# A change to a kernel

A Trainium2 kernel in raw Bass. Each change is traced through the code before it is run; then its result is given, and at the end why.

## The inputs

From the reference program:

~~~python
D_MODEL = 2048
BATCH = 1
SEQ = 256
DEPTH = 1
GRID_W = 64
CTX_LEN = 256
HA = 8
DK_A = 128
DV_A = 128
WK_A = HA * DK_A
WA = HA * DV_A
CHUNK_A = 64
POOL_WINDOWS = (2, 4, 8, 16)
N_POOL = 4
POOL_GW = 256
WB = N_POOL * POOL_GW
HQ = 8
HKV = 2
GQ = HQ // HKV
HD = 128
WC = HQ * HD
WINDOW = 128
BLOCK_Q = 128
ROPE_THETA = 10000.0
N_BRANCH = 3
BRANCH_W = 1024
D_FF = 4 * D_MODEL
N_ADA = 6
LN_EPS = 1e-5
RMS_EPS = 1e-6
ALPHA = (2.0 * DEPTH) ** 0.25
BETA = (8.0 * DEPTH) ** -0.25
COL_AQ = 0
COL_AI = COL_AQ + WK_A
COL_AG = COL_AI + WA
COL_AFF = COL_AG + WA
COL_AFB = COL_AFF + WK_A
COL_B = COL_AFB + WK_A
COL_CQ = COL_B + WB
COL_CK = COL_CQ + WC
COL_CV = COL_CK + HKV * HD
COL_GATE = COL_CV + HKV * HD
N_COLS = COL_GATE + N_BRANCH * D_MODEL
kernel_name = 'hybrid_dit_hgrn2_pool_swa_trunk'
_drawn_inputs = setup_inputs
def setup_inputs(seed: int = 0) -> dict:
    key = jax.random.key(seed)
    ks = jax.random.split(key, 20)
    def nrm(k, shape, s):
        return jax.random.normal(k, shape, jnp.float32) * s
    return {
        'x': nrm(ks[0], (BATCH, SEQ, D_MODEL), 1.0),
        'c': nrm(ks[1], (BATCH, D_MODEL), 1.0),
        'ctx': nrm(ks[2], (BATCH, CTX_LEN, D_MODEL), 1.0),
        'c_ctx': nrm(ks[3], (D_MODEL,), 1.0),
        'w_ada': nrm(ks[4], (DEPTH, D_MODEL, N_ADA * D_MODEL), 0.3 * D_MODEL ** -0.5),
        'b_ada': nrm(ks[5], (DEPTH, N_ADA * D_MODEL), 0.02),
        'w_in': nrm(ks[6], (DEPTH, D_MODEL, N_COLS), D_MODEL ** -0.5),
        'hgrn_lb': nrm(ks[7], (DEPTH, 2, WK_A), 0.1),
        'hgrn_norm': 1.0 + nrm(ks[8], (DEPTH, WA), 0.1),
        'pool_w': nrm(ks[9], (DEPTH, N_POOL, POOL_GW, POOL_GW), POOL_GW ** -0.5),
        'pool_scale': 1.0 + nrm(ks[10], (DEPTH, WB), 0.1),
        'attn_sink': nrm(ks[11], (DEPTH, HQ), 0.5),
        'w_branch': nrm(ks[12], (DEPTH, N_BRANCH, BRANCH_W, D_MODEL), BRANCH_W ** -0.5),
        'w_out': nrm(ks[13], (DEPTH, D_MODEL, D_MODEL), BETA * D_MODEL ** -0.5),
        'ln1_g': 1.0 + nrm(ks[14], (DEPTH, D_MODEL), 0.1),
        'ln1_b': nrm(ks[15], (DEPTH, D_MODEL), 0.02),
        'w_ff1': nrm(ks[16], (DEPTH, D_MODEL, D_FF), D_MODEL ** -0.5),
        'w_ff2': nrm(ks[17], (DEPTH, D_FF, D_MODEL), BETA * D_FF ** -0.5),
        'ln2_g': 1.0 + nrm(ks[18], (DEPTH, D_MODEL), 0.1),
        'ln2_b': nrm(ks[19], (DEPTH, D_MODEL), 0.02),
    }
def setup_inputs(seed=0):
    import zlib
    import numpy as np
    out = dict(_drawn_inputs(seed))
    spreads = {}
    factors = {'ctx': 8.0,
     'c_ctx': 8.0,
     'b_ada': 3.76,
     'hgrn_norm': 23.758,
     'pool_scale': 8.0,
     'attn_sink': 8.0,
     'ln1_b': 2.745,
     'ln2_b': 2.931}
    for name, (base, spread) in spreads.items():
        noise = np.random.default_rng([zlib.crc32(name.encode()), seed]).standard_normal(out[name].shape)
        drawn = base * np.exp(spread * noise) if base else spread * noise
        out[name] = jnp.asarray(drawn.astype(out[name].dtype))
    for name, factor in factors.items():
        out[name] = (out[name] * factor).astype(out[name].dtype)
    return out
~~~

## The kernel

This version passes the check below. Parts that the changes do not touch are left out, as marked.

~~~python
from contextlib import ExitStack
import numpy as np
import concourse.bass as bass
from concourse import mybir
F32 = mybir.dt.float32
F32R = mybir.dt.float32r
U8 = mybir.dt.uint8
ALU = mybir.AluOpType
ACT = mybir.ActivationFunctionType
AX = mybir.AxisListType.X
P = 128
D = 2048
T = 256
C = 256
KT = D // P
PW = 512
CK = 4
HEADS = 8
HD = 128
# ... lines 20 to 39 left out
class Stream:
# ... lines 41 to 43 left out
        self.split_order, self.halves = [], {}
        self.ring = RAW + EXTRA
        self.slots, self.uses, self.holder = [], [], []
    def add(self, kind, name, n, src, index, halves=2):
        self.place[name, n] = at = len(self.order)
        slot = at % self.ring
        before = [m for m in range(at) if self.slots[m] == slot]
        self.slots.append(slot)
        self.uses.append(len(before) + 1)
        self.holder.append(before[-1] if before else None)
        self.nth[name, n] = self.count[kind]
        self.count[kind] += 1
        self.order.append((kind, name, n, src, index))
        if kind == "s":
            self.split_order.append((name, n))
            first = sum(count for _, count in self.halves.values())
            self.halves[name, n] = (first, halves)
# ... lines 61 to 68 left out
    def split(self, name, n):
        return sum(self.halves[name, n])
# ... lines 71 to 85 left out
    for kt in range(KT):
# ... lines 87 to 90 left out
        if kt in (1, 5, 9, 14):
# ... lines 92 to 130 left out
ST = stream()
class Panels:
# ... lines 133 to 136 left out
        self.last, self.base, self.before, self.own = {}, {}, {}, {}
    def together(self, banks, order, who):
        for at, (name, n, h) in enumerate(order):
# ... lines 140 to 146 left out
        for name, own in banks.items():
# ... lines 148 to 152 left out
    def add(self, name, first, chunks, banks, who):
        for n in range(first, first + chunks):
            for h in range(2):
                if n == first + chunks - 1 and h == 1:
                    self.base[name, first] = self.blocks
                    self.blocks += len(banks)
                    self.last[ST.half(name, n, h)] = ("blk_done", self.blocks)
                else:
                    self.used += 1
                    self.last[ST.half(name, n, h)] = ("w_used", self.used)
        self.before[name, first] = [self.bank.get(b) for b in banks]
        self.own[name, first] = self.emptied[who]
        for b in banks:
            self.emptied[who] += 1
            self.bank[b] = (who, self.emptied[who])
SIDE = ("side 0", "side 1", "side 2", "side 3")
def panels():
    pn = Panels()
    four = (0, 1, 2, 3)
# ... lines 172 to 175 left out
        if step >= KEY_LAG and (step - KEY_LAG) % 4 == 3:
            order.append(("keys", (step - KEY_LAG) // 4, 0))
    pn.together({"vals": four, "keys": ("side 2", "side 3")}, order, "A")
    pn.add("vals", 4, 4, four, "A")
# ... lines 180 to 190 stand in the diff
            pn.add("gates", 24 * j + 6 * pp + 4, 2, (2, 3), "V")
    for i in range(4):
        pn.add("out", 4 * i, 4, (0, 1) if i % 2 == 0 else (2, 3), "V")
    for f in range(4):
        for i in range(4):
            pn.add("mlp", 32 * f + 4 * i, 4, (four, SIDE)[i % 2], "V")
        for i in range(4):
            pn.add("mlp", 32 * f + 16 + 4 * i, 4, (0, 1) if i % 2 == 0 else (2, 3), "V")
    return pn
PN = panels()
def build(nc, vecs, cst, rcnt, masks, xT, xtok, rows, w_ad1, w_ada, w_in, w_ck, w_cv, pool_w, w_br, w_out, w_f1, w_f2, outT):
    weights_of = {"w_ad1": w_ad1, "w_ada": w_ada, "w_in": w_in, "w_ck": w_ck, "w_cv": w_cv, "w_br": w_br, "w_out": w_out,
                  "w_f1": w_f1, "w_f2": w_f2}
    with ExitStack() as ctx:
        KB = 1024
# ... lines 206 to 208 left out
        def at(name, shape, off, dt=F32):
            return nc.alloc_sbuf_tensor_at(name, shape, dt, offset=base + int(off))
        slots = [at(f"raw{n}", [P, CK, PW], off * KB)
                 for n, off in enumerate((0, 8, 16, 24, 160, 168, 184, 208))]
        whi = at("whi", [P, 4, 2, PW], 32 * KB, F32R)
        wlo = at("wlo", [P, 4, 2, PW], 48 * KB, F32R)
        whi_end = at("whi_end", [P, 4, 2, PW], 128 * KB, F32R)
        wlo_end = at("wlo_end", [P, 4, 2, PW], 144 * KB, F32R)
        HALVES = ST.split(*ST.split_order[-1])
# ... lines 218 to 242 left out
        q_t = ctx_half("q_t", 0, HEADS)
        ya = ctx_half("ya", 8, HEADS)
        cq = ctx_half("cq", 24, HEADS)
        xb = ctx_half("xb", 16, HEADS)
# ... lines 247 to 284 left out
        ks = at("ks", [P, 2, T], 160 * KB)
        pin = at("pin", [P, 2, 272], 168 * KB)
        win = [at("win0", [P, 2, 272], 168 * KB + 2304), at("win1", [P, 2, 272], 168 * KB + 4608)]
        pd = at("pd", [P, HEADS, T], 176 * KB)
# ... lines 289 to 294 stand in the diff
        asum_hi = at("asum_hi", [P, PW], 216 * KB + 4 * K_COS, F32R)
        onesR = at("onesR", [P, P], 216 * KB + 4480, F32R)
        sg = at("sg", [P, 2, PW], 212 * KB)
        sq = at("sq", [P, 4, T], 212 * KB)
# ... lines 299 to 310 left out
        both = at("both", [P, 2, 2], 216 * KB + 5952)
        col = at("col", [P, 2, 8], 216 * KB + 6080)
        ones = at("ones", [P, P], 222 * KB)
        main = ctx.enter_context(nc.psum_tensor("main", [P, 4, 512], F32))
        side = ctx.enter_context(nc.psum_tensor("side", [P, 4, 512], F32))
        ADA_PS = 448
        def sem(name):
            return ctx.enter_context(nc.semaphore(name))
# ... lines 319 to 321 left out
        ended = {"w_used": sem("w_used"), "blk_done": sem("blk_done")}
        w_used, blk_done = ended["w_used"], ended["blk_done"]
        freed = {"A": sem("freed_by_act"), "V": sem("freed_by_dve")}
        (vec_in, mods_in, cst_in, mask_in, pool_ld, ax_ld, g1_ld, ln_ld, g2_ld, stored, silu_sig, silu_in, silu_hi, am_out, am_used,
# ... lines 326 to 338 stand in the diff
        def level_blocks(t, h):
            return t.rearrange("p e (n a h) -> p (e n) a h", a=2, h=h)
        def keys_of(unit):
            return slice(384, 512) if unit % 2 == 0 else slice(256, 384)
        def heads_of(it, b):
            first = (it % 2) * PW + HD * b
            return slice(first, first + HD)
        def cols(n):
            return slice(PW * n, PW * (n + 1))
# ... lines 348 to 355 left out
        def _(sp):
            for n, (kind, name, k, src, index) in enumerate(ST.order):
# ... lines 358 to 361 left out
                if ST.holder[n] is not None:
# ... lines 363 to 365 left out
                    elif was == "s":
                        sp.wait_ge(lo_made, ST.split(old, o))
# ... lines 368 to 380 left out
            for q in (1, 3):
                sp.wait_ge(y_out, q + 1)
                sp.dma_start(outT[0, :, cols(q)], res[:, 0, cols(q)]).then_inc(stored, 16)
            for n, q in enumerate((3, 2)):
                sp.wait_ge(row_out, n + 1)
                sp.dma_start(outT[1, :, cols(q)], res[:, 1, cols(q)]).then_inc(stored, 16)
            sp.wait_ge(y_out, 5)
            sp.dma_start(outT[1, :, cols(0)], res[:, 1, cols(0)]).then_inc(stored, 16)
        @block.scalar
        def _(act):
            A = nc.scalar.activation
            drain = nc.scalar.drain
            def split(name, n, halves=None):
                slot = ST.slot(name, n)
                act.wait_ge(raw_full[slot], ST.full(name, n))
                for h in halves or ST.halves_of(name, n):
                    q = ST.half(name, n, h)
                    if half_before(q):
                        which, count = half_before(q)
                        act.wait_ge(ended[which], count)
                    nc.scalar.copy(half_at(q)[0], slots[slot][:, 2 * h:2 * h + 2]).then_inc(hi_made, 1)
# ... lines 402 to 404 left out
            def blk(name, first, b):
                act.wait_ge(blk_done, PN.base[name, first] + b + 1)
# ... lines 407 to 409 left out
            A(sm[:].rearrange("p v k -> p (v k)"), vv[:, V_C:V_C + 2 * KT], ACT.Sigmoid).then_inc(silu_sig, 1)
            act.wait_ge(silu_in, 1)
            act.wait_ge(cleared, 1)
            nc.scalar.copy(sR[:, :, 0:2], sm[:].rearrange("p v k -> p k v")).then_inc(silu_hi, 1)
            def sums_out(n):
# ... lines 415 to 417 left out
                nc.scalar.copy(am[:, n % 2, 0:256], side[:, 1, 256 * (n % 2):256 * (n % 2) + 256]).then_inc(am_out, 1)
# ... lines 419 to 425 left out
            for kt in range(KT):
                sums_out(kt)
                modulated(kt)
                if kt == 0:
                    act.wait_ge(vals_in, 16)
                    nc.scalar.copy(whi[:, 0], slots[ST.slot("vals", 0)][:, 0:2]).then_inc(hi_made, 1)
# ... lines 432 to 440 left out
            def values_out(t):
                for b in range(4):
                    blk("vals", 4 * t, b)
                    nc.scalar.copy((vc, vl)[b // 2][:, b % 2, PW * t:PW * (t + 1)],
                                   main[:, b]).then_inc(freed["A"], 1)
            split("vals", 4)
            values_out(0)
            for b in range(2):
                blk("keys", 0, b)
                nc.scalar.copy(ak[:, b], side[:, 2 + b]).then_inc(freed["A"], 1)
# ... lines 451 to 455 left out
            for b in range(2):
                blk("cv", 0, b)
                nc.scalar.copy(av[:, 2 * b:2 * b + 2].rearrange("p a n -> p (a n)"),
                               main[:, 2 + b]).then_inc(freed["A"], 1)
            def key_copy(it):
                act.wait_ge(key_tr, it + 1)
                nc.scalar.copy(kcT[:], side[:, 0:2].rearrange("p a b -> p (a b)")).then_inc(key_cp, 1)
            def state_copy(it):
                act.wait_ge(st_ps, it + 1)
                nc.scalar.copy(st[:, 4 * it:4 * it + 4].rearrange("p a b -> p (a b)"), side[:, 2]).then_inc(st_cp, 1)
            def gate_log(it, b):
                L = zLs[b % 2]
                drain()
                A(L[:], z4[:, b], ACT.Abs)
                drain()
                A(L[:], L[:], ACT.Exp, scale=-1.0)
                drain()
                A(L[:], L[:], ACT.Ln, bias=1.0).then_inc(z_log, 1)
            def gate_keys(it, b):
                act.wait_ge(z_arg, it * 4 + b + 1)
                A(kctx[:, b], zLs[b % 2][:, 0:C], ACT.Exp).then_inc(key_in, 1)
            act.wait_ge(cleared, 2)
            nc.scalar.preload_act_table_set("natural_log_exp_and_others")
            for it in range(4):
# ... lines 480 to 489 left out
                for b in range(4):
                    if b == 3 and it:
                        gate_keys(it - 1, 3)
                    if b in (0, 3):
# ... lines 494 to 499 stand in the diff
                    key_copy(2)
                if k == 2:
                    state_copy(2)
                if 1 <= k < 5:
                    gate_keys(3, k - 1)
# ... lines 505 to 517 stand in the diff
                A(o_r[i], side[:, 0:2].rearrange("p a (c b) -> p (a c) b", b=T), ACT.Ln, scale=4.0 / HD,
                  bias=4.0 * RMS_EPS)
                drain()
                A(o_r[i], o_r[i], ACT.Exp, scale=-0.5).then_inc(o_rs, 1)
                nc.scalar.preload_act_table_set("exp_and_others")
            def level_scores(i, k):
# ... lines 524 to 526 left out
                for tile in range(2):
                    half = 1 - tile if LEVELS[k] == 128 else tile
                    last = nc.scalar.copy(pT[:, tile, :, half * P:(half + 1) * P],
                                          side[:, 2 * (k % 2) + tile].rearrange("p (e t) -> p e t", e=4))
                last.then_inc(lv_cp, 1)
# ... lines 532 to 537 stand in the diff
                nc.scalar.copy(ks[64:128, 0], ak[0:64, h, C:]).then_inc(at_sw, 1)
            nc.scalar.preload_act_table_set("exp_and_others")
            for i in range(2):
                for k in range(12):
                    split_after("mix", 12 * i + k)
# ... lines 543 to 555 stand in the diff
                        act.wait_ge(lv_arg, i * 9 + k + 1)
                        t = lv[k % 2][:].rearrange("p a e t -> p (a e t)")
                        A(t, t, ACT.Exp).then_inc(lv_exp, 1)
                    if k == 9:
                        act.wait_ge(lv_sc, i * 9 + 8)
                        A(lv[1][:, 0], lf[:, 4 * i:4 * i + 4], ACT.Exp)
                        A(lv[1][:, 1], lf[:, 4 * i + 8:4 * i + 12], ACT.Exp).then_inc(o_exp, 1)
# ... lines 563 to 568 stand in the diff
                nc.scalar.copy(yR[j % 2][:, :, 0], (ya, xb, cq)[j]).then_inc(y_hi, 1)
            def sum_high(n):
                act.wait_ge(at_rot, 2)
                act.wait_ge(ada_used, n * 4 + 4)
                if n > 8:
                    act.wait_ge(asum_ps, n)
                nc.scalar.copy(asum_hi[:], asum[:]).then_inc(sum_hi, 1)
            def gate_out(j, pp):
                first = 24 * j + 6 * pp
                for t in range(2):
                    blk("gates", first, t)
                    A(sg[:, t], main[:, t], ACT.Tanh, scale=0.5).then_inc(freed["A"], 1)
            def attended(h, e):
                act.wait_ge(at_o, h * 4 + e + 1)
                nc.scalar.copy(cq[:, h * 4 + e], side[:, 3, 0:T]).then_inc(at_y, 1)
            def attend(h, k):
                u, odd = divmod(k - ATTEND - 2, 2)
                if not odd and 0 <= u < 8:
                    act.wait_ge(at_max, h * 8 + u + 1)
                    c = col[:, u % 2]
                    A(pr[:, u % 2], side[:, u % 2], ACT.Exp, bias=c[:, 2:3], scale=SCALE, accum_out=c[:, 3:4])
                    sink = h * 4 + (V_SINK + u // 2)
                    A(c[:, 4:5], vv[:, sink:sink + 1], ACT.Exp, bias=c[:, 2:3]).then_inc(at_exp, 1)
                u, odd = divmod(k - ATTEND - 4, 2)
                if not odd and 0 <= u < 8:
                    act.wait_ge(at_tr, h * 8 + u + 1)
                    nc.scalar.copy(prT[:, (u // 2) % 2, :, (u % 2) * P:(u % 2 + 1) * P],
# ... lines 596 to 599 left out
            def pools_out():
                for b in range(8):
                    act.wait_ge(pool_ps, b // 2 * 2 + 2 if b < 6 else b + 1)
                    A(xb[:, b], side[:, (b % 7) // 2, (b % 7) % 2 * T:(b % 7) % 2 * T + T], ACT.Identity,
                      scale=vv[:, V_PSC + b:V_PSC + b + 1]).then_inc(pool_y, 1)
# ... lines 605 to 631 left out
            def merged_hi(pp):
                act.wait_ge(m_tr, pp + 1)
                src = side[:, 2 * (pp % 2):2 * (pp % 2) + 2].rearrange("p a (c b) -> p (a c) b", b=T)
                nc.scalar.mul(mR[:, 4 * pp:4 * pp + 4, 0], src, 0.5).then_inc(m_hi, 1)
            for pp in range(4):
                for k in range(6):
# ... lines 638 to 644 left out
                    if pp < 2 and k == 4:
                        act.wait_ge(ax_ld, 16)
                        nc.scalar.mul(ax[:, pp], ax[:, pp], ALPHA).then_inc(ax_in, 1)
            nc.scalar.preload_act_table_set("natural_log_exp_and_others")
            for n in range(15):
                split_after("out", n)
                if n == 0:
                    act.wait_ge(blk_done, PN.base["gates", 70] + 2)
# ... lines 653 to 655 left out
            def inverse_std(n, t):
                act.wait_ge(var_in, 2 * n + t + 1)
                A(rs[:, t:t + 1], mv[:, t, 1:2], ACT.Ln, bias=LN_EPS)
                drain()
                A(rs[:, t:t + 1], rs[:, t:t + 1], ACT.Exp, scale=-0.5).then_inc(rs_out, 1)
            inverse_std(0, 0)
            act.wait_ge(nm_out, 1)
# ... lines 663 to 666 left out
            def h2_high(q, own, nth):
                act.wait_ge(h2_tr, nth + 1)
                if q >= 2:
                    act.wait_ge(h2_lo, 2 * q + 2)
# ... lines 671 to 676 left out
                affine(h2[:, 4 * q + 1, 0], 1).then_inc(h2_hi, 1)
# ... lines 678 to 680 left out
                affine(h4[:, q % 2, 3], 3).then_inc(h2_hi, 1)
            def hidden_in(f, i):
                if f or i:
                    act.wait_ge(hid_lo, 4 * f + i)
                for b in range(4):
                    blk("mlp", 32 * f + 4 * i, b)
                    nc.scalar.copy(sq[:, b], (main, side)[i % 2][:, b, 0:T]).then_inc(hid_in, 1)
            def hidden_high(f, i):
                act.wait_ge(hid_pos, 4 * f + i + 1)
                A(hid[:, 4 * i:4 * i + 4, 0], sq[:], ACT.Square).then_inc(hid_hi, 1)
# ... lines 691 to 702 left out
            for f in range(4):
                for n in range(32):
# ... lines 705 to 712 left out
                    if f == 1 and n == 1:
                        act.wait_ge(x1_done, 1)
# ... lines 715 to 717 left out
            act.wait_ge(y_out, 1)
            act.dma_start(outT[0, :, cols(0)], res[:, 0, cols(0)]).then_inc(stored, 16)
            act.wait_ge(y_out, 3)
            act.dma_start(outT[0, :, cols(2)], res[:, 0, cols(2)]).then_inc(stored, 16)
            inverse_std(1, 1)
            for n, q in enumerate((3, 2, 1)):
                act.wait_ge(scaled, n + 1)
                nc.scalar.copy(res[:, 1, cols(q)], side[:, q]).then_inc(row_out, 1)
            act.wait_ge(row_out, 3)
# ... lines 727 to 729 left out
        def _(pool):
            nc.gpsimd.memset(sR[:].rearrange("p k n -> p (k n)"), 0.0).then_inc(cleared, 1)
            pool.wait_ge(mask_in, 16)
            nc.gpsimd.tensor_copy(mk[:], mk_in[:]).then_inc(cleared, 1)
            TT = nc.gpsimd.tensor_tensor
# ... lines 735 to 741 left out
            def level_args(i, k):
                h = LEVELS[k]
                t = lv[k % 2]
                if h == 0:
                    for n in range(2):
                        own = slice(4 * i + 8 * n, 4 * i + 8 * n + 4)
# ... lines 748 to 790 left out
            def merge(j, pp):
                for t in range(2):
                    drain()
                    pool.wait_ge(freed["V"], PN.own["gates", 24 * j + 6 * pp + 4] + t + 1)
# ... lines 795 to 798 left out
            for n in range(4):
# ... lines 800 to 802 left out
                src, lo, hi = pin, 0, 272
                for step in range(n + 1):
# ... lines 805 to 807 left out
                    lo, hi = lo + left, hi - right
# ... lines 809 to 825 left out
            for n in range(16):
                pool.wait_ge(hid_hi, n + 1)
                TT(sq[:], sq[:], sq[:], ALU.mult)
                drain()
                own = slice(n % 4 * 4, n % 4 * 4 + 4)
                TT(hid[:, own, 1], sq[:], hid[:, own, 0].bitcast(F32), ALU.subtract).then_inc(hid_lo, 1)
        @block.vector
        def _(dve):
            TT, TS, STT = nc.vector.tensor_tensor, nc.vector.tensor_scalar, nc.vector.scalar_tensor_tensor
            drain = nc.vector.drain
            def split(name, n, halves=None):
                slot = ST.slot(name, n)
                for h in halves or ST.halves_of(name, n):
                    q = ST.half(name, n, h)
                    dve.wait_ge(hi_made, q + 1)
                    TT(half_at(q)[1], slots[slot][:, 2 * h:2 * h + 2], half_at(q)[0].bitcast(F32),
                       ALU.subtract).then_inc(lo_made, 1)
# ... lines 843 to 845 left out
            def blk(name, first, b):
                dve.wait_ge(blk_done, PN.base[name, first] + b + 1)
# ... lines 848 to 860 left out
            def sum_low(n):
                dve.wait_ge(sum_hi, n - 7)
                TT(asum_lo[:], asum[:], asum_hi[:].bitcast(F32), ALU.subtract).then_inc(sum_lo, 1)
# ... lines 864 to 909 left out
            def gate_block(it, b, backward):
# ... lines 911 to 915 left out
                STT(zm[:], z, 0.0, L[:], ALU.max, ALU.add)
                STT(z, z, 0.0, L[:], ALU.min, ALU.subtract)
# ... lines 918 to 936 left out
            for it in range(4):
                for k in range(4):
                    split_after("forget", 4 * it + k)
                    for _ in range(1 if it else 2):
                        ada_sum(done)
# ... lines 942 to 954 stand in the diff
                if LEVELS[k]:
                    TT(t[:, 0], t[:, 0], q_t[:, 4 * i:4 * i + 4], ALU.mult).then_inc(lv_op, 1)
                else:
                    TT(t[:, 1], t[:, 0], t[:, 1], ALU.add).then_inc(lv_op, 1)
# ... lines 959 to 969 left out
            def outputs(i):
# ... lines 971 to 973 left out
                for e in range(4):
                    last = STT(ya[:, i * 4 + e], o_r[i][:, e], vv[:, i * 4 + (V_NORM + e):i * 4 + (V_NORM + e + 1)],
                               ya[:, i * 4 + e], ALU.mult, ALU.mult)
                last.then_inc(y_done, 1)
            for i in range(2):
                for k in range(12):
                    if 1 <= k < 10:
                        level_operands(i, k - 1)
                    split_after("mix", 12 * i + k)
                    if i == k == 0:
                        dve.wait_ge(asum_ps, 8)
                        dve.wait_ge(cleared, 2)
# ... lines 986 to 989 left out
                    if k == 10:
                        dve.wait_ge(o_exp, i + 1)
                        q4 = q_t[:, 4 * i:4 * i + 4]
                        TT(lv[1][:, 0], lv[1][:, 0], q4, ALU.mult)
                        TT(lv[1][:, 1], lv[1][:, 1], q4, ALU.mult).then_inc(o_op, 1)
# ... lines 995 to 1009 stand in the diff
            nc.vector.tensor_copy(onesR[:], ones[:])
            STT(shift[:], sc2, 1.0, l1b, ALU.add, ALU.mult)
            drain()
            TT(sh2, sh2, shift[:], ALU.add)
            STT(sc2, sc2, 1.0, l1g, ALU.add, ALU.mult)
            def branch_low(j):
                dve.wait_ge(y_hi, j + 1)
                TT(yR[j % 2][:, :, 1], (ya, xb, cq)[j], yR[j % 2][:, :, 0].bitcast(F32),
                   ALU.subtract).then_inc(y_lo, 1)
            def branch_out(j, pp):
                first = 24 * j + 6 * pp + 4
                for t in range(2):
                    dve.wait_ge(freed["A"], PN.own["gates", first - 4] + t + 1)
                    blk("gates", first, t)
                    if j == 0:
                        STT(m_t[:, t, cols(pp)], sg[:, t], 1.0, main[:, 2 + t], ALU.add,
                            ALU.mult).then_inc(freed["V"], 1)
                    else:
# ... lines 1028 to 1030 left out
                        STT(gz[:, 2 * t:2 * t + 2], as_rows(sg[:, t]), 1.0, as_rows(main[:, 2 + t]),
                            ALU.add, ALU.mult).then_inc(freed["V"], 1)
# ... lines 1033 to 1074 left out
            def merged_lo(pp):
                dve.wait_ge(m_hi, pp + 1)
                src = side[:, 2 * (pp % 2):2 * (pp % 2) + 2].rearrange("p a (c b) -> p (a c) b", b=T)
                STT(mR[:, 4 * pp:4 * pp + 4, 1], src, 0.5, mR[:, 4 * pp:4 * pp + 4, 0].bitcast(F32),
                    ALU.mult, ALU.subtract).then_inc(m_lo, 1)
# ... lines 1080 to 1095 left out
            def out_rows(i, t):
                blk("out", 4 * i, t)
                out = res[:, t, cols(i)]
                TT(out.rearrange("p (a b) -> p a b", b=C), as_rows(main[:, 2 * (i % 2) + t]), in_rows(g1b, i),
                   ALU.mult).then_inc(freed["V"], 1)
# ... lines 1101 to 1104 left out
                if i == 3:
                    drain()
                    nc.vector.bn_aggr(mv[:, t], stat[:, t].rearrange("p a b -> p (a b)")).then_inc(var_in, 1)
            for n in range(15):
                split_after("out", n)
                if n == 0:
                    merged_lo(3)
                    dve.wait_ge(ax_in, 2)
# ... lines 1113 to 1119 left out
            dve.wait_ge(rs_out, 1)
            TS(nm[:, 0:1], mv[:, 0, 0:1], -1.0, rs[:, 0:1], ALU.mult, ALU.mult).then_inc(nm_out, 1)
            def h2_low(q, own, nth):
                src = side[:, 2 * (q % 2):2 * (q % 2) + 2].rearrange("p a (c b) -> p (a c) b", b=T)
                dve.wait_ge(h2_hi, 2 * nth + 1)
# ... lines 1125 to 1130 left out
                for h in range(2):
                    if h:
                        dve.wait_ge(h2_hi, 2 * nth + 2)
                    two = slice(4 * q + 2 * h, 4 * q + 2 * h + 2)
                    TT(h2[:, two, 1, own], h4[:, q % 2, 2 * h:2 * h + 2, own], h2[:, two, 0, own].bitcast(F32),
                       ALU.subtract).then_inc(h2_lo, 1)
            def hidden_out(f, i):
                for b in range(4):
                    dve.wait_ge(hid_in, 16 * f + 4 * i + b + 1)
                    TT(sq[:, b], sq[:, b], (main, side)[i % 2][:, b, T:2 * T], ALU.add).then_inc(freed["V"], 1)
                drain()
                nc.vector.tensor_scalar_max(sq[:], sq[:], 0.0).then_inc(hid_pos, 1)
            def ff_out(f, i, t):
                blk("mlp", 32 * f + 16 + 4 * i, t)
                src, out = main[:, 2 * (i % 2) + t], acc[:, t, cols(i)]
                if f == 0:
                    nc.vector.tensor_copy(out, src).then_inc(freed["V"], 1)
                elif f < 3:
                    TT(out, out, src, ALU.add).then_inc(freed["V"], 1)
                else:
                    out = res[:, t, cols(i)]
                    TT(out, src, g2b[:, cols(i)], ALU.mult).then_inc(freed["V"], 1)
            def ff_rows(i, t):
# ... lines 1154 to 1158 left out
                if i == 3:
                    drain()
                    nc.vector.bn_aggr(mv[:, t], stat[:, t].rearrange("p a b -> p (a b)")).then_inc(var_in, 1)
            def last_rows(t):
                dve.wait_ge(rs_out, 3)
                for q in range(4):
# ... lines 1165 to 1168 left out
                    STT(out, out, rs[:, t:t + 1], lnb[:, cols(q)], ALU.mult, ALU.add).then_inc(y_out, 1)
            def residual_rows(t, i):
# ... lines 1171 to 1177 left out
                if t == 1 and i == 3:
                    last.then_inc(x1_done, 1)
# ... lines 1180 to 1189 left out
            dve.wait_ge(rs_out, 2)
# ... lines 1191 to 1234 left out
            def centre(q):
                out = res[:, 1, cols(q)]
                return STT(out, out, mv[:, 1, 0:1], lng[:, cols(q)], ALU.subtract, ALU.mult)
            centre(3).then_inc(centred, 1)
            dve.wait_ge(rs_out, 4)
            TS(diag[:], cs[:, K_ID:K_ID + P], rs[:, 1:2], None, ALU.mult).then_inc(diag_made, 1)
            centre(2).then_inc(centred, 1)
            centre(1).then_inc(centred, 1)
# ... lines 1243 to 1245 left out
            STT(out, out, rs[:, 1:2], lnb[:, cols(0)], ALU.mult, ALU.add).then_inc(y_out, 1)
        @block.tensor
        def _(pe):
            mm = nc.tensor.matmul
            def bank(name, first, b):
                need = PN.before[name, first][b]
                if need:
                    pe.wait_ge(freed[need[0]], need[1])
            def half_ready(name, n, h):
                q = ST.half(name, n, h)
                pe.wait_ge(lo_made, q + 1)
                return q % 4
            def three(out, w_hi, w_lo, x_hi, x_lo, start, stop):
# ... lines 1259 to 1265 stand in the diff
                            ready(n, h)
                        par = half_ready(name, first + n, h)
# ... lines 1268 to 1278 stand in the diff
                            last.then_inc(w_used, 1)
# ... lines 1280 to 1287 stand in the diff
                for b in blocks:
                    if n == 0 and h == 0:
                        bank(name, first, b)
                    for j in range(2):
                        kt = 4 * n + 2 * h + j
                        mm(parts(ps, b)[:, :, TILES[0]], w_hi[:, j, P * b:P * (b + 1)], h2[:, kt, :, TILES[0]],
                           start=kt == 0, stop=False, skip_group_check=True)
            def wide(name, first, ps, ready=None, between=lambda k: None, apart=0):
                for n in range(4):
                    for h in range(2):
# ... lines 1298 to 1300 left out
                        w_hi, w_lo = half_at(ST.half(name, first + n, h))
                        for b in range(4):
                            if n == 0 and h == 0 and not apart:
                                bank(name, first, b)
                            for j in range(2):
                                kt, own = 4 * n + 2 * h + j, slice(P * b, P * (b + 1))
                                if n < apart:
                                    mm(parts(ps, b)[:, :, TILES[1]], w_hi[:, j, own], h2[:, kt, :, TILES[1]],
                                       start=False, stop=False, skip_group_check=True)
                                else:
                                    mm(ps[:, b], w_hi[:, j, own], h2[:, kt].rearrange("p v t -> p (v t)"),
                                       start=kt == 0, stop=kt == 15, skip_group_check=True)
                            for j in range(2):
                                kt, own = 4 * n + 2 * h + j, slice(P * b, P * (b + 1))
# ... lines 1315 to 1321 left out
            def tokens(name, first, chunks, banks, x, ready=None, between=lambda k: None, apart=0, second=None):
                def half(n, h, t):
                    half_ready(name, first + n, h)
                    w_hi, w_lo = half_at(ST.half(name, first + n, h))
                    if n == 0 and h == 0:
                        bank(name, first, t)
                    for j in range(2):
                        kt = 4 * n + 2 * h + j
                        start, stop = kt == 0, kt == 4 * chunks - 1
                        own = slice(P * t, P * (t + 1))
# ... lines 1332 to 1390 left out
            def value_unit(kt, b):
# ... lines 1392 to 1394 left out
                par = half_ready("vals", n, h)
# ... lines 1396 to 1403 left out
            def key_unit(kt, b):
                n, j = kt // 4, kt % 4
                par = half_ready("keys", n, 0)
                w_hi, w_lo = (w[:, par].rearrange("p a (c n) -> p (a c) n", c=2) for w in (whi, wlo))
                own = slice(P * b, P * (b + 1))
# ... lines 1409 to 1460 left out
            def ada_spread(n):
# ... lines 1462 to 1464 left out
                pe.wait_ge(sum_lo, n - 7)
                mm(side[:, 2], onesR[:], asum_hi[:], start=True, stop=False)
                mm(side[:, 2], onesR[:], asum_lo[:], start=False, stop=True).then_inc(asum_ps, 1)
            for n in range(4, 8):
                for h in range(2):
                    par = half_ready("vals", n, h)
# ... lines 1471 to 1475 left out
            for n in range(2):
                for h in range(2):
                    par = half_ready("cv", n, h)
                    w_hi, w_lo = (w[:, par].rearrange("p a (c n) -> p (a c) n", c=2) for w in (whi, wlo))
                    for b in range(2):
                        if n == 0 and h == 0:
                            bank("cv", 0, b)
                        for j in range(4):
                            kt = 8 * n + 4 * h + j
                            x, start, stop = (hC, hL)[b], kt == 0, kt == KT - 1
                            for tile in range(2):
                                out, own = main[:, 2 + b, 256 * tile:256 * (tile + 1)], slice(P * tile, P * (tile + 1))
                                mm(out, x[:, kt, 0, own], w_hi[:, j], start=start and tile == 0, stop=False,
                                   skip_group_check=tile == 1)
                                mm(out, x[:, kt, 0, own], w_lo[:, j], start=False, stop=False,
                                   skip_group_check=tile == 1)
                                last = mm(out, x[:, kt, 1, own], w_hi[:, j], start=False, stop=stop,
                                          skip_group_check=tile == 1)
# ... lines 1494 to 1523 left out
            def query(k):
# ... lines 1525 to 1553 left out
            def outputs(i):
                pe.wait_ge(lv_cp, i * 9 + 9)
                pe.wait_ge(o_op, i + 1)
                for e in range(4):
                    out = side[:, 2 + e // 2, T * (e % 2):T * (e % 2 + 1)]
                    own = slice(PW * i + HD * e, PW * i + HD * (e + 1))
# ... lines 1560 to 1780 left out
~~~

## The check

Each version is built for the chip and then run in the instruction-level simulator with its race detector on. The run must end, and the outputs must be finite and agree with the reference within bounds. A version can fail by a data race, a semaphore race, a deadlock, NaN or inf, wrong values, a read of memory that it has not written, or a refusal by the build. The simulator fills memory that was never written with NaN and refuses most reads of bytes that still belong to an earlier tile. The race detector takes semaphore waits and drains, with what follows from them, as order. Queue order serves between TensorE's matmuls and transposes, except in the row-tile case below; on another engine it does not order a compute instruction's write after an earlier compute instruction's read, whatever the distance. It also counts as data races, when nothing orders them, two engines on one PSUM bank and 32-partition quadrant, reads included; two matmuls from different row tiles of one tiling mode into one bank and quadrant; and two Pool instructions in which different Q7 cores both read or both write the same 16 partitions, the cores being counted from each operand's start partition. A wait on an engine's compute instruction covers its earlier compute instructions. Most reads of SBUF or PSUM bytes last written under another tensor's name are refused, padding included.

## Change 1, to the kernel above

~~~diff
--- before.py
+++ after.py
@@ -180,11 +180,11 @@
     pn.add("cv", 0, 2, (2, 3), "A")
     for it in range(4):
         pn.add("forget", 4 * it, 4, four, "A")
-    pn.add("query", 0, 4, four, "A")
+    pn.add("query", 0, 4, four, "V")
     pn.add("query", 4, 4, four, "V")
     for i in range(2):
-        for n, who in enumerate("VAV"):
-            pn.add("mix", 12 * i + 4 * n, 4, four, who)
+        for n in range(3):
+            pn.add("mix", 12 * i + 4 * n, 4, four, "V")
     for j in range(3):
         for pp in range(4):
             pn.add("gates", 24 * j + 6 * pp, 4, (0, 1), "A")
@@ -289,6 +289,7 @@
         ax = at("ax", [P, 2, D], 192 * KB)
         o_s = [cq[:, 4:8], lv[1][:, 0]]
         o_r = [xb[:, 4:8], lv[1][:, 1]]
+        zg = at("zg", [P, 4, T], 212 * KB)
         avg = at("avg", [P, 4, HD], 208 * KB)
         asum = at("asum", [P, PW], 210 * KB)
         asum_lo = at("asum_lo", [P, PW], 210 * KB, F32R)
@@ -326,13 +327,13 @@
          mods_made, h_hi, h_lo, z_log, z_arg, key_in, key_tr, key_cp, st_ps, st_cp, asum_ps, bc_used, lv_arg,
          lv_exp, lv_op, lv_sc, lv_cp, o_exp, o_op, o_ps, o_sq, o_ms, o_rs, y_done, gs_sig, at_sw, at_rot,
          at_v, at_sc, at_max, at_exp, at_norm, at_tr, at_cp, at_o, at_y, y_hi, y_lo, pool_diff, pool_ps, pool_y, m_done,
-         m_tr, m_hi, m_lo, ax_in, var_in, rs_out, nm_out, h2_tr, h2_hi, h2_lo, x1_done, hid_in, hid_pos, hid_hi, hid_lo, y_out, cleared, sum_hi, sum_lo, centred, diag_made, scaled, row_out, vals_in) = (
+         m_tr, m_hi, m_lo, ax_in, var_in, rs_out, nm_out, h2_tr, h2_hi, h2_lo, x1_done, hid_in, hid_pos, hid_hi, hid_lo, y_out, cleared, sum_hi, sum_lo, centred, diag_made, scaled, row_out, vals_in, half_in) = (
             sem(x) for x in (
             "vec_in mods_in cst_in mask_in pool_ld ax_ld g1_ld ln_ld g2_ld stored silu_sig silu_in silu_hi am_out am_used "
             "mods_made h_hi h_lo z_log z_arg key_in key_tr key_cp st_ps st_cp asum_ps bc_used lv_arg "
             "lv_exp lv_op lv_sc lv_cp o_exp o_op o_ps o_sq o_ms o_rs y_done gs_sig at_sw at_rot "
             "at_v at_sc at_max at_exp at_norm at_tr at_cp at_o at_y y_hi y_lo pool_diff pool_ps pool_y m_done "
-            "m_tr m_hi m_lo ax_in var_in rs_out nm_out h2_tr h2_hi h2_lo x1_done hid_in hid_pos hid_hi hid_lo y_out cleared sum_hi sum_lo centred diag_made scaled row_out vals_in").split())
+            "m_tr m_hi m_lo ax_in var_in rs_out nm_out h2_tr h2_hi h2_lo x1_done hid_in hid_pos hid_hi hid_lo y_out cleared sum_hi sum_lo centred diag_made scaled row_out vals_in half_in").split())
         n_done = [sem("n_done_first"), sem("n_done_second")]
         def head_blocks(t, g, h):
             return t[:, 4 * g:4 * g + 4].rearrange("p e (n a h) -> p (e n) a h", a=2, h=h)
@@ -494,6 +495,10 @@
                         drain()
                     blk("forget", 4 * it, b)
                     nc.scalar.copy(z4[:, b], main[:, b]).then_inc(freed["A"], 1)
+            def halves(name, first, out):
+                for b in range(4):
+                    blk(name, first, b)
+                    nc.scalar.copy(out[:, b], main[:, b, T:2 * T]).then_inc(half_in, 1)
             for k in range(8):
                 split_after("query", k)
                 if k == 1:
@@ -505,13 +510,12 @@
                 if k < 4:
                     gate_log(3, k)
                 if k == 3:
-                    for b in range(4):
-                        blk("query", 0, b)
-                        nc.scalar.copy(q_t[:, b], main[:, b, 0:T]).then_inc(freed["A"], 1)
+                    halves("query", 0, q_t[:, 0:4])
                 if k == 5:
                     key_copy(3)
                 if k == 6:
                     state_copy(3)
+            halves("query", 4, q_t[:, 4:8])
             def inverse_rms(i):
                 nc.scalar.preload_act_table_set("natural_log_exp_and_others")
                 act.wait_ge(o_ms, i + 1)
@@ -532,6 +536,7 @@
             def swap(h):
                 g4 = cq[:, 4 * h:4 * h + 4]
                 drain()
+                act.wait_ge(freed["V"], PN.own["mix", 12 * h + 4] + 4)
                 nc.scalar.copy(qs[0:64], g4[64:128])
                 nc.scalar.copy(qs[64:128], g4[0:64])
                 nc.scalar.copy(ks[0:64, 0], ak[64:128, h, C:])
@@ -543,13 +548,12 @@
                     if i and k == 0:
                         inverse_rms(0)
                     if k == 3:
+                        halves("mix", 12 * i, zg)
                         for b in range(4):
-                            blk("mix", 12 * i, b)
-                            A(ya[:, i * 4 + b], main[:, b, 0:T], ACT.Tanh, scale=0.5).then_inc(gs_sig, 1)
+                            act.wait_ge(freed["V"], PN.own["mix", 12 * i] + b + 1)
+                            A(ya[:, i * 4 + b], zg[:, b], ACT.Tanh, scale=0.5).then_inc(gs_sig, 1)
                     if k == 7:
-                        for b in range(4):
-                            blk("mix", 12 * i + 4, b)
-                            nc.scalar.copy(cq[:, i * 4 + b], main[:, b, 0:T]).then_inc(freed["A"], 1)
+                        halves("mix", 12 * i + 4, cq[:, 4 * i:4 * i + 4])
                     if k in (2, 3):
                         level_scores(i, k - 2)
                     if k < 9:
@@ -563,6 +567,9 @@
                     if k == 11:
                         act.wait_ge(o_ps, i + 1)
                         A(o_s[i], side[:, 2:4].rearrange("p a (c b) -> p (a c) b", b=T), ACT.Square).then_inc(o_sq, 1)
+                        if i:
+                            act.wait_ge(y_done, 1)
+                        halves("mix", 12 * i + 8, xb[:, 4 * i:4 * i + 4])
             swap(0)
             def branch_high(j):
                 act.wait_ge(*((y_done, 2), (pool_y, 8), (at_y, 8))[j])
@@ -942,13 +949,18 @@
                         done += 1
                     if it:
                         gate_block(it - 1, k, it == 3)
+            def sums(name, first, out):
+                before = first if name == "query" else 8 + first
+                for b in range(4):
+                    dve.wait_ge(half_in, before + b + 1)
+                    TT(out[:, b], out[:, b], main[:, b, 0:T], ALU.add).then_inc(freed["V"], 1)
             for k in range(8):
                 split_after("query", k)
                 if k < 4:
                     gate_block(3, k, True)
-            for b in range(4):
-                blk("query", 4, b)
-                nc.vector.tensor_copy(q_t[:, 4 + b], main[:, b, 0:T]).then_inc(freed["V"], 1)
+                if k == 3:
+                    sums("query", 0, q_t[:, 0:4])
+            sums("query", 4, q_t[:, 4:8])
             def level_operands(i, k):
                 t = lv[k % 2]
                 dve.wait_ge(lv_exp, i * 9 + k + 1)
@@ -995,15 +1007,15 @@
                     if 4 <= k < 11:
                         level_scores(i, k - 2)
                     if k == 3:
-                        for b in range(4):
-                            blk("mix", 12 * i, b)
-                            dve.wait_ge(gs_sig, i * 4 + b + 1)
-                            STT(ya[:, i * 4 + b], ya[:, i * 4 + b], 1.0, main[:, b, 0:T], ALU.add,
-                                ALU.mult).then_inc(freed["V"], 1)
+                        sums("mix", 12 * i, zg)
+                    if k == 4:
+                        dve.wait_ge(gs_sig, i * 4 + 4)
+                        out = ya[:, 4 * i:4 * i + 4]
+                        STT(out, out, 1.0, zg[:], ALU.add, ALU.mult)
+                    if k == 7:
+                        sums("mix", 12 * i + 4, cq[:, 4 * i:4 * i + 4])
                     if k == 11:
-                        for b in range(4):
-                            blk("mix", 12 * i + 8, b)
-                            nc.vector.tensor_copy(xb[:, i * 4 + b], main[:, b, 0:T]).then_inc(freed["V"], 1)
+                        sums("mix", 12 * i + 8, xb[:, 4 * i:4 * i + 4])
             l1g, l1b = vv[:, V_L1G:V_L1G + KT], vv[:, V_L1B:V_L1B + KT]
             sh2, sc2 = mods2[:, 0:KT], mods2[:, KT:2 * KT]
             drain()
@@ -1259,7 +1271,10 @@
                 mm(out, w_hi, x_hi, start=start, stop=False)
                 mm(out, w_hi, x_lo, start=False, stop=False)
                 return mm(out, w_lo, x_hi, start=False, stop=stop)
+            def parts(ps, b):
+                return ps[:, b].rearrange("p (v t) -> p v t", v=2)
             def features(name, first, x, lo, hi, ready=None, between=lambda k: None, middle=lambda k: None):
+                both = hi - lo == T
                 for n in range(4):
                     for h in range(2):
                         if ready is not None:
@@ -1268,11 +1283,21 @@
                         for b in range(4):
                             if n == 0 and h == 0:
                                 bank(name, first, b)
-                            for j in range(2):
-                                kt = 4 * n + 2 * h + j
-                                w_hi, w_lo = (w[:, par, j, P * b:P * (b + 1)] for w in (whi, wlo))
-                                last = three(main[:, b, 0:hi - lo], w_hi, w_lo, x[:, kt, 0, lo:hi], x[:, kt, 1, lo:hi],
-                                             kt == 0, kt == 15)
+                            own = slice(P * b, P * (b + 1))
+                            if both:
+                                for j in range(2):
+                                    kt = 4 * n + 2 * h + j
+                                    mm(parts(main, b), whi[:, par, j, own], x[:, kt, :, lo:hi],
+                                       start=kt == 0, stop=kt == 15, skip_group_check=True)
+                                for j in range(2):
+                                    kt = 4 * n + 2 * h + j
+                                    last = mm(main[:, b, 0:T], wlo[:, par, j, own], x[:, kt, 0, lo:hi],
+                                              start=False, stop=kt == 15, skip_group_check=True)
+                            else:
+                                for j in range(2):
+                                    kt = 4 * n + 2 * h + j
+                                    last = three(main[:, b, 0:hi - lo], whi[:, par, j, own], wlo[:, par, j, own],
+                                                 x[:, kt, 0, lo:hi], x[:, kt, 1, lo:hi], kt == 0, kt == 15)
                             if n == 3 and h == 1:
                                 last.then_inc(blk_done, 1)
                         if n < 3 or h == 0:
@@ -1280,8 +1305,6 @@
                         if h == 0:
                             middle(n)
                     between(n)
-            def parts(ps, b):
-                return ps[:, b].rearrange("p (v t) -> p v t", v=2)
             def ahead(name, first, ps, n, h, blocks):
                 pe.wait_ge(hi_made, ST.half(name, first + n, h) + 1)
                 w_hi, _ = half_at(ST.half(name, first + n, h))
~~~

### Trace

1. Hunks in order.
- Panels: "query" 0 and all "mix" groups now free banks under "V".
- `zg`: [P,4,256] F32 at 212 KB.
- New semaphore `half_in`.
- ACT `halves`: copies `main[:, b, T:2T]` to `q_t`, `zg`, `cq`, `xb`. New calls at query k=3, after query, and at mix k=3, 7, 11.
- `swap`: new wait on `freed["V"]`.
- Tanh now reads `zg` after `freed["V"]`. At k=11 with i=1 there is a wait on `y_done`.
- DVE `sums`: adds `main[:, b, 0:T]` to the copied half. The single gate STT moves to k=4.
- PE `features`: when `hi - lo == T`, one 512-column matmul with w_hi over both halves of x, plus w_lo into columns 0:256. `parts` moves up.

2. Do the new products sum to the old value? Before: w_hi·x_hi + w_hi·x_lo + w_lo·x_hi in columns 0:256. Now columns 0:256 hold w_hi·x_hi + w_lo·x_hi and columns 256:512 hold w_hi·x_lo. `sums` adds the two. The same three terms result.

3. PSUM flags in one bank. First trip n=0, h=0: kt=0 has start over all 512 columns, kt=1 accumulates, then w_lo for kt 0 and 1 with `start=False`. The Trainium skill's PSUM page says a start clears the bits of the whole bank in the written quadrants and sets those it writes, so w_lo adds. Middle n=1, h=1: kt 6 and 7, no start. Last: kt 14 and 15, with the final w_lo matmul carrying stop and `blk_done`. Matmuls complete in program order, so that increment covers the upper half too. Output is 512 F32, one bank. The moving operand `x[:, kt, :, lo:hi]` is [P,2,256], the shape `h2[:, kt, :, TILES[0]]` already has in `ahead`. `both` is local to `features`, and `parts` is defined before it.

4. `half_in` counts. ACT order: query 0 gives 1–4, query 4 gives 5–8, mix 0 gives 9–12, mix 4 13–16, mix 8 17–20, mix 12 21–24, mix 16 25–28, mix 20 29–32. DVE waits `before + b + 1`: query 0 waits 1–4; query 4, 5–8; mix 0, 8+0+1=9; mix 12, 21; mix 20, 29–32. All agree, with one incrementing engine.

5. Bank conflicts. ACT reads bank b after `blk(name, first, b)`; DVE reads it after `half_in`; PE rewrites it after `freed["V"]`, through `PN.before`. So PE write, ACT read, DVE read, PE write form a chain. ACT on b+1 beside DVE on b are different banks. `TT(out[:, b], out[:, b], main[...])` has one PSUM input, which is legal.

6. Does every panel entry match an increment? Query 0: four V increments at k=3; query 4: four. Each mix group: four from `sums`. The old STT and copies no longer increment. V totals reach 8 after query, then mix 0 own = 8, mix 4 own = 12, mix 12 own = 20. `act.wait_ge(freed["V"], PN.own["mix", 12 * i] + b + 1)` asks 9 to 12 at i=0, the numbers given by mix 0. Pool's wait lines for `xb` are left out; `xb` stayed a V panel.

7. `q_t` on DVE: is `sums` followed by a same-engine read without order? The read is in `level_operands`. The skill's VectorE page warns that such a read is not safe by queue order. For `q_t[:, 0:4]`: `sums("query", 4)` waits `half_in` 5, from ACT after `blk_done` of query 4, which PE produced after waiting the V frees of query 0. Covered. `q_t[:, 4:8]` is read at i=1, after mix `half_in` waits that follow PE's wait on query 4's frees. Covered.

8. `zg` at i=0. ACT writes the halves, DVE adds, ACT Tanh waits V 9–12 and increments `gs_sig` 1–4. DVE at k=4 waits `gs_sig` 4, then `STT(out, out, 1.0, zg[:], ...)`. That wait also covers DVE's own writes of `zg`, since Tanh waited on them. At i=1 ACT overwrites `zg`: `blk("mix", 12, 0)` follows PE's wait on the V frees of mix 8, which DVE issued after the STT and after its `gs_sig` wait. Both earlier readers are covered.

9. `zg` bytes: 4·256·4 = 4096, so 212 KB to 216 KB. `asum` ends at 212 KB and `asum_hi` starts past 216 KB. `sg` and `sq` share the range but are written later, in gates and the MLP. The raw slot at 208 KB covers it too; `avg` and `asum` lie in that slot, so it has to be retired by the time they are live. Left-out allocations (247–284, 299–310) may touch the range; no printed line puts a live tensor there in mix. Each `zg` read follows a write under that name.

10. `cq` and `swap`. ACT writes the half, DVE finishes it, `swap(h)` waits V own of mix 12h+4 plus 4: exactly that group. ACT's later write of `cq[:, 4:8]` at i=1, k=7 overlaps `o_s[0]`; ACT passed `inverse_rms(0)` with `o_ms` at i=1, k=0, so its PE reader was done. Rope readers are partly left out; the swapped parts come after `swap`.

11. `xb[:, 4:8]` is `o_r[0]`, read by DVE `outputs(0)`. ACT now writes it at i=1, k=11, behind `act.wait_ge(y_done, 1)`. Can `y_done` 1 come after DVE blocks in `sums("mix", 20)`? The call of `outputs(0)` is left out, but the old DVE copy to `xb[:, 4:8]` stood where `sums` stands and would have destroyed `o_r[0]` had the call come later. So the call precedes, and no cycle forms.

12. Deadlock at query k=3. DVE blocks on `half_in` after `gate_block(3, 3)`, which needs `z_log` from `gate_log(3, 3)`; ACT issues that before `halves`. ACT already blocked on this `blk_done` in the same place, after the same `split_after`. After query, ACT now blocks where DVE did, with both engines' query splits issued. No new cycle.

13. Deadlock in mix. k=3: ACT waits V from `sums`; DVE first does `level_operands(i, 2)`, needing the exp of ACT's k=2. Closes. k=7: ACT already blocked here; DVE has issued `level_operands(i, 6)` and `level_scores(i, 5)`, and operand 7 needs ACT's k=7 exp, which stands behind the same block, so the passing PE order did not need it.

14. k=11 is the tightest. ACT frees mix 8's half only after `act.wait_ge(o_ps, i + 1)`, and PE needs the V frees before mix 12. If PE issued `outputs(0)` after mix 12's bank wait there would be a cycle. The PE call is left out. Its inputs are ready by DVE's k=10 (`o_op`, `lv_cp` 9) and ACT takes `o_ps` at k=11, ahead of chunk 12's iteration, which points to a call around chunks 10–11. Open only by that unseen line.

15. Weighing. Counts, accumulation and orders close on printed lines. What remains is left-out: the neighbours of 212 KB, the place of PE `outputs(0)`, and Pool's waits. The riskiest new access is ACT's rewrite of `zg` at i=1, closed by `need = PN.before[...]` with `pe.wait_ge(freed[need[0]], need[1])`. The forecast is a pass.

Verdict before the run: it passes the check (chance of passing: 82 in 100).

### Result

The version passed the check. It also gave the right result on a Trainium2 chip.

## Why change 1 passed

A near version deadlocked:

~~~text
DeadlockException: Deadlock detected!
simulate(): machine quiescent with 66 timeline(s) still parked — deadlock:
  core 0 I-1463: parked on SemWait { wait: SyncWait { sync_type: semaphore, id: 123, ant_name: Some("freed_by_dve"), wait_mode: sem_ge_imm, wait_value: Some(9), wait_reg: None }, receive_overhead_ns: 8 }
  core 0 I-3262: parked on SemWait { wait: SyncWait { sync_type: semaphore, id: 154, ant_name: Some("lv_sc"), wait_mode: sem_ge_imm, wait_value: Some(4), wait_reg: None }, receive_overhead_ns: 35 }
[cut]
~~~

From that version to this one:

~~~diff
--- before.py
+++ after.py
@@ -549,4 +549,5 @@
                         inverse_rms(0)
                     if k == 3:
+                        halves("mix", 12 * i, zg)
                         for b in range(4):
                             act.wait_ge(freed["V"], PN.own["mix", 12 * i] + b + 1)
~~~

The easiest place to break is mix k=3, where ACT and DVE now each wait for the other within one panel. DVE's `sums("mix", 12 * i, zg)` waits for `half_in` before it adds `main[:, b, 0:T]` and increments `freed["V"]`. ACT's Tanh waits for that `freed["V"]`.

The line that keeps this right is `halves("mix", 12 * i, zg)`, placed ahead of the Tanh loop. At i=0 it raises `half_in` from 8 to 12, `sums` waits for 9 to 12, and `freed["V"]` goes from 8 to 12, which Tanh awaits.

The near version differs only by lacking that line. Its `half_in` stays at 8 when ACT reaches its wait for 9. DVE waits for `half_in` 9, and ACT waits for `freed["V"]` 9. The printed part of the message shows a wait of the second kind: `freed_by_dve`, `wait_value: Some(9)`. It names no engine, and PE's bank wait before mix 4 asks for the same value; the wait for `half_in` is not in the printed part. The wait on `lv_sc` 4 is likely a follower, since ACT no longer reaches its later level work.

The rule comes from the code: the increment that a wait needs must not stand behind that wait in a ring of engines. The sum itself holds because the w_lo matmuls use `start=False` on columns 0:256, whose bits the w_hi matmuls have set, and so add there, as the Trainium skill's PSUM page states; `sums` then adds columns 0:256 to ACT's copy of columns 256:512.

The trace in hindsight. The forecast was right. Steps 4 and 8 decide it: the `half_in` counts, and the order copy, add, Tanh at k=3. Step 6's "mix 0 own = 8" is confirmed by the near version's wait for 9. One claim in step 3 is false: `h2[:, kt, :, TILES[0]]` in `ahead` is not [P,2,256]. In `wide`, the whole `h2[:, kt]` fills the 512 columns of `ps[:, b]`, and `TILES[1]` is multiplied apart from `TILES[0]`, so `TILES[0]` is only a part of the 256 tokens. The form with two strided halves is the same, and the verdict does not rest on the width.

Steps 9 and 14 rested on left-out lines, the neighbours of 212 KB and the place of PE's `outputs(0)`. Step 6 left Pool's waits open, and step 11 inferred the place of DVE's `outputs(0)` from the old copy. The pass settles these for the checker; the right result on the chip agrees for that run.

To carry over. When one panel's evacuation is split between two engines, check for each panel that the first engine's copy and its increment stand before that engine's own wait for the second engine's result.
